# A change to a kernel

A Trainium2 kernel in raw Bass. Each change is traced through the code before it is run; then its result is given, and at the end why.

## The inputs

From the reference program:

~~~python
D_MODEL = 1024
BATCH = 1
SEQ = 256
DEPTH = 1
CHUNK = 64
Q_BLOCK = 128
SSM_WIDTH = D_MODEL // 2
SSM_GROUP = 16
SSM_GROUPS = SSM_WIDTH // SSM_GROUP
SSM_STATE = 64
ATT_HEADS = 4
ATT_SUB_DIM = 64
ATT_V_DIM = 2 * ATT_SUB_DIM
ATT_QK_WIDTH = ATT_HEADS * 2 * ATT_SUB_DIM
ATT_V_WIDTH = ATT_HEADS * ATT_V_DIM
IN_WIDTH = SSM_WIDTH + 2 * ATT_QK_WIDTH + ATT_V_WIDTH + 2 * D_MODEL
N_EXPERTS = 32
TOP_K = 4
D_EXPERT = D_MODEL
SWIGLU_ALPHA = 1.702
SWIGLU_LIMIT = 7.0
MOE_BLOCK = 256
RMS_EPS = 1e-6
kernel_name = "hybrid_s5_diffattn_moe_block"
~~~

The reference program's inputs, by name, type and shape:

~~~text
x: float32 [1, 256, 1024]
norm1_g: float32 [1, 1024]
w_in: float32 [1, 1024, 4096]
b_gate: float32 [1, 2048]
ssm_a_re: float32 [1, 32, 64]
ssm_a_im: float32 [1, 32, 64]
ssm_log_dt: float32 [1, 32]
ssm_b_re: float32 [1, 32, 64, 16]
ssm_b_im: float32 [1, 32, 64, 16]
ssm_c_re: float32 [1, 32, 16, 64]
ssm_c_im: float32 [1, 32, 16, 64]
ssm_d: float32 [1, 512]
ssm_w_glu: float32 [1, 512, 512]
ssm_b_glu: float32 [1, 512]
q_norm_g: float32 [1, 64]
k_norm_g: float32 [1, 64]
lambda_q1: float32 [1, 64]
lambda_k1: float32 [1, 64]
lambda_q2: float32 [1, 64]
lambda_k2: float32 [1, 64]
subln_g: float32 [1, 128]
w_proj_ssm: float32 [1, 512, 1024]
w_proj_att: float32 [1, 512, 1024]
w_out: float32 [1, 1024, 1024]
norm2_g: float32 [1, 1024]
w_router: float32 [1, 1024, 32]
b_router: float32 [1, 32]
w_up: float32 [1, 32, 1024, 2048]
b_up: float32 [1, 32, 2048]
w_down: float32 [1, 32, 1024, 1024]
b_down: float32 [1, 32, 1024]
~~~

## The kernel

This version passes the check below. Parts that the changes do not touch are left out, as marked.

~~~python
import math
from contextlib import ExitStack
import concourse.bass as bass
from concourse import mybir
ALU = mybir.AluOpType
ACT = mybir.ActivationFunctionType
F32 = mybir.dt.float32
I32 = mybir.dt.int32
U32 = mybir.dt.uint32
AX = mybir.AxisListType.X
P = 128
D = 1024
TOK = 256
TT = TOK // P
KT = D // P
G, PS, H = 32, 64, 16
GG = G // 2
S = G * H
L = P // H
NC = TOK // L
HEADS, SUB = 4, 64
AW = HEADS * 2 * SUB
WIN = S + 3 * AW + 2 * D
CHUNK = 64
E, TOPK = 32, 4
SLOTS = 64
EXTRA = TOK * TOPK // (SLOTS + 1)
TURN = E // 2
ALPHA, LIMIT, EPS = 1.702, 7.0, 1e-6
LAMBDA_INIT = 0.8 - 0.6 * math.exp(0.0)
BIG = 1e30
ROUND = 1.5 * 2.0 ** 23
TWO_PI_1 = 6.28125
TWO_PI_2 = 0.0019350051879882812
TWO_PI_3 = 2 * math.pi - TWO_PI_1 - TWO_PI_2
PIECE = 256
PIECES = 25
LC = 3 * E
RING = 3
SEMS = """diag scale_ps ident a_in c_in b_in vec_in d_in lam_in dve_step pool_step x_sq x_var x_rs xn xT_ps xT dt aT_in
 aT_ps cT_ps trig sincos win_t cp_ready u_sb dram_out u_back q_sq v_sb qk_var qk_rs qk_tm wT_ps wT_sb
 kk_ps kk_sb kk_d m_zero m_in cp_zero U_ps U_sb st_ps st_sb sT_ps s_prev y_ps y_sb yT_ps gelu_sq
 gelu_w gelu_s yT glu_ps glu_s yg gate_sb qkT_ps qkT kz_fill score smax prob lam_e lam_n wt w_ps
# ... lines 44 to 50 stand in the diff
        KB = 256
        arena = ctx.enter_context(nc.sbuf_tensor("arena", [P, 207 * KB], F32))
        u_dram = nc.dram_tensor("u_scratch", (TOK, S), F32, kind="Internal").ap()
        table_dram = nc.dram_tensor("table_scratch", (P, 3), I32, kind="Internal").ap()
        def at(kb, *dims):
            n = 1
            for d in dims:
                n *= d
            o = int(kb * KB)
            v = arena[:, o:o + n]
            names = "abcd"[:len(dims)]
            if len(dims) > 1:
                v = v.rearrange(f"p ({' '.join(names)}) -> p {' '.join(names)}",
                                **{k: d for k, d in zip(names, dims)})
            return v
        UT, DT = KT // 2, KT // 4
        SHARED = UT - 2
        ORDER = (SHARED, *range(SHARED), SHARED + 1)
        ORDER_0 = (0, 2, 1, 3)
        ORDER_LAST = (*range(SHARED, UT), *range(SHARED))
        up_w = [[at(16 * j, 2, 2, D) for j in range(UT)] for _ in range(2)]
        up_w[1][SHARED:] = [at(kb, 2, 2, D) for kb in (104, 160)]
        dn_w = [[at(kb, 4, D) for kb in (64, 80)], [at(kb, 4, D) for kb in (176, 120)]]
        CW = 9 * H
        CR = at(0, GG, 2, CW)
# ... lines 76 to 87 left out
        wg = at(68, 4, 4, P)
# ... lines 89 to 130 left out
        iota = at(201.5, 5 * SLOTS)
# ... lines 132 to 153 left out
        lamv = sm(33, 8)
        subg = sm(41, 1)
        qg = sm(42, 1)
        kg = sm(43, 1)
        dts = sm(44, 2)
        pa = sm(48, 4, GG)
        tr = sm(112, 6, GG)
        mg = sm(208, 2, GG)
        qv = sm(240, 2, TT, 8)
        smx = sm(272, 2, 2)
        nmx = sm(276, 2, 2)
        rsum = sm(280, 2, 2)
        rinv = sm(284, 2, 2)
        warm = sm(288, 1)
        hv = sm(454, TT)
        hrs = sm(456, TT)
        g2 = sm(458, KT)
        g2_rows = sm(466, KT)
        xs_right = sm(474, 1)
        e8r, e8i = sm(290, GG), sm(306, GG)
        cfr, cfi = sm(322, GG), sm(338, GG)
        t16 = [sm(354 + 16 * i, GG) for i in range(6)]
        natA = at(158, 4, P)
        lamrow = at(198, 4, SUB)
# ... lines 178 to 185 stand in the diff
        lin_t = at(138, 4 * P)
# ... lines 187 to 193 stand in the diff
        selg = at(197.5, TT, SLOTS)
        R1 = at(192, TT * E)
        wr = at(193, KT, LC)
        brb = at(196, E)
        one_k = at(196.25, TT, E, TOPK)
        gw_k = at(148, TT, E, TOPK)
        lg = at(202.75, TT, E)
        top_v = at(203, TT, 8)
        top_w = at(203.25, TT, 8)
        gw = at(203.5, TT, 2, E)
        rank = at(149, TT, E)
        cnt = at(204, E)
        ovf = at(204.125, E)
        ovt = at(204.25, E)
        cum = at(204.375, E)
        before = at(204.5, E)
        tabf = at(204.625, 16)
        gwT = at(148, TOK)
        h_junk = at(198, 512)
        iota_e = at(197.25, E)
        xrow = at(198, 4 * P)
        table_row = at(150, 3 * P).bitcast(I32)
        top_i = at(203.375, TT * 8).bitcast(U32).rearrange("p (t n) -> p t n", t=TT)
        table_i = at(203.4375, 4).bitcast(I32)
        B = [ctx.enter_context(nc.psum_tensor(f"bank{i}", [P, 512], F32)) for i in range(8)]
# ... lines 219 to 222 left out
        up_in = [[ctx.enter_context(nc.semaphore(f"up{i}_in")) for i in range(UT)]] * 2
        up_in[1] = up_in[0][:SHARED] + [ctx.enter_context(nc.semaphore(f"up{i}_in_odd")) for i in range(SHARED, UT)]
        dn_in = [[ctx.enter_context(nc.semaphore(f"dn{i}_in_{parity}")) for i in range(DT)]
                 for parity in ("even", "odd")]
# ... lines 227 to 259 left out
        w_up, w_dn, b_up = a["w_up"][0], a["w_down"][0], a["b_up"][0]
# ... lines 261 to 265 left out
        def _(sp):
            def load_up_tile(b, e, parity, j):
                sp.dma_start(up_w[parity][j],
                             w_up[bass.ds(e, 1), 2 * P * j:2 * P * (j + 1), :]
                             .rearrange("o (p r) (h n) -> p (o r) h n", r=2, h=2)).then_inc(up_in[parity][j], 16)
            def load_dn(b, e, parity, j):
                sp.dma_start(dn_w[parity][j],
                             w_dn[bass.ds(e, 1), 4 * P * j:4 * P * (j + 1), :]
                             .rearrange("o (p r) n -> p (o r) n", p=P)).then_inc(dn_in[parity][j], 16)
            for t in range(TT):
                sp.dma_start(hx[:, t, :], a["x"][0, P * t:P * t + P, :]).then_inc(x_in[t], 16)
            for dst, src in piece(0):
                sp.dma_start(dst, src).then_inc(slot_in[0], 16)
# ... lines 279 to 285 left out
            for i in (*range(21), PIECES - 1, *range(21, PIECES - 1)):
# ... lines 287 to 299 left out
                if i > 0:
                    for dst, src in piece(i):
                        sp.dma_start(dst, src).then_inc(arrived, 16)
# ... lines 303 to 310 left out
                        sp.dma_start(lamrow[:, n, :], a[name][0:1, :].to_broadcast([P, SUB]))\
                          .then_inc(s["lam_in"], 16)
                if i == 4:
                    skip = a["ssm_d"][0:1, :].rearrange("o (i q n) -> o q i n", i=4, q=4)
                    for q in range(4):
                        sp.dma_start(dB[32 * q:32 * q + 32].rearrange("p i t h -> p i (t h)"),
                                     skip[:, q].to_broadcast([32, 4, 2 * H])).then_inc(s["d_in"], 16)
                if i == 5:
                    sp.dma_start(bgate, a["b_gate"][0].rearrange("(n p) -> p n", p=P),
                                 allow_slow_non_contiguous=True).then_inc(s["vec_in"], 16)
                    sp.dma_start(subg, a["subln_g"][0].rearrange("(p o) -> p o", o=1)).then_inc(s["vec_in"], 16)
                if i == 6:
                    for t in range(4):
                        sp.dma_start(bglu[32 * t:32 * t + 32],
                                     a["ssm_b_glu"][0][P * t:P * t + P].rearrange("(q r) -> r q", q=4),
                                     allow_slow_non_contiguous=True).then_inc(s["vec_in"], 16)
                if i == 7:
                    for t in range(2):
                        for dst, name in ((qg, "q_norm_g"), (kg, "k_norm_g")):
                            sp.dma_start(dst[64 * t:64 * t + 64], a[name][0].rearrange("(p o) -> p o", o=1))\
                              .then_inc(s["vec_in"], 16)
                if i == 16:
                    sp.wait_ge(s["y_ps"], 1)
                    sp.wait_ge(s["yT_ps"], 2)
                for k in ups_after.get(i, ()):
# ... lines 336 to 342 stand in the diff
            for q in range(4):
                sp.dma_start(bup[E * q:E * q + E], b_up[:, 512 * q:512 * q + 512]).then_inc(bup_in, 16)
# ... lines 345 to 350 stand in the diff
                    load_up_tile(b, e, parity, k)
            def load_ahead(b, e, parity):
                sp.wait_ge(s["up_used"], UT * b - UT)
                for k in range(SHARED, UT):
                    load_up_tile(b, e, parity, k)
            def load_downs(b, e, parity):
                for j in range(DT):
                    sp.wait_ge(s["dn_used"], DT * b - 2 * DT + j + 1)
# ... lines 359 to 371 stand in the diff
                    load_up_tile(1, 1, 1, j)
# ... lines 373 to 382 stand in the diff
                load_ahead(b + 1, after, 1)
                load_downs(b + 1, after, 1)
                load_up(b + 1, after_up, 1)
                load_ahead(b + 2, later, 0)
                load_downs(b + 2, later, 0)
            load_up(TURN, expert_of(TURN), 0)
            load_ahead(TURN + 1, expert_of(TURN + 1), 1)
            with sp.Fori(TURN + 1, last_b, 2) as b:
                this, after, later = expert_of(b), expert_of(b + 1), expert_of(b + 2)
                after_up = expert_of(b + 1)
                load_up(b, this, 1)
                load_downs(b, this, 1)
                load_ahead(b + 1, after, 0)
                load_up(b + 1, after_up, 0)
                load_downs(b + 1, after, 0)
                load_ahead(b + 2, later, 1)
            last = expert_of(last_b)
            sp.wait_ge(s["up_used"], UT * last_b - UT + ORDER_LAST.index(0) + 1)
            load_up_tile(last_b, last, 1, 0)
            sp.wait_ge(s["up_used"], UT * last_b - UT + ORDER_LAST.index(1) + 1)
            for r, arrived in enumerate((s["up_tail"], up_in[1][1])):
                sp.dma_start(up_w[1][1][:, r], w_up[bass.ds(last, 1), 2 * P:4 * P, :]
                             .rearrange("o (p r) (h n) -> r p (o h) n", r=2, h=2)[r]).then_inc(arrived, 16)
            sp.wait_ge(s["dn_used"], DT * last_b - 2 * DT + 1)
            load_dn(last_b, last, 1, 0)
            sp.wait_ge(s["dn_used"], DT * last_b - 2 * DT + 2)
            for half, arrived in enumerate((s["dn_tail"], dn_in[1][1])):
# ... lines 410 to 418 left out
        def _(pool):
# ... lines 420 to 424 left out
            pool.memset(warm, 0.0).then_inc(s["warm"], 1)
            pool.wait_ge(s["warm"], 1)
# ... lines 427 to 447 left out
            pool.iota(iota, pattern=[[1, 5 * SLOTS]], base=1, channel_multiplier=0,
# ... lines 449 to 491 left out
            pool.wait_ge(s["lg_ps"], 2)
            for n in range(2):
                pool.dma_start(bdn[E * n:E * n + E, :], a["b_down"][0][:, 512 * n:512 * n + 512]).then_inc(s["bd_in"], 16)
            pool.memset(iota[:, 4 * SLOTS:], 4.0 * TOK).then_inc(s["loop_z"], 1)
# ... lines 496 to 501 left out
        def _(pe):
# ... lines 503 to 507 left out
            def transposes(jobs):
                for dst, src in jobs:
                    last = pe.transpose(dst, src, ident[0:src.shape[0], 0:src.shape[0]])
# ... lines 511 to 543 left out
            for i in range(2, 8):
                if i == 4:
                    pe.wait_ge(s["cT"], 1)
                for t in range(TT):
                    z_piece(i, xnT, 2 * (i // 2) + t, t)
            def gate_tile(n):
# ... lines 550 to 558 left out
                last.then_inc(s["gate_ps"] if n % 2 == 0 else piece_used, 1)
# ... lines 560 to 664 left out
            def glu():
                pe.wait_ge(s["wg"], 1)
                pe.wait_ge(s["yT"], 2)
                for q2 in range(4):
                    for q in range(4):
                        last = pe.matmul(B[q2 // 2][:, TOK * (q2 % 2):TOK * (q2 % 2) + TOK],
                                         wg[:, q, q2, :],
# ... lines 672 to 697 left out
            for n in range(KT):
# ... lines 699 to 702 left out
                if n == 4:
                    pe.wait_ge(s["o_read"], 2)
# ... lines 705 to 727 left out
            def up_bias(b, banks=(0, 1)):
                pe.wait_ge(bup_in, 64)
                pe.wait_ge(s["bsel"], b + 1)
                for n in banks:
                    for h in range(2):
                        rows = slice(E * (2 * h + n), E * (2 * h + n) + E)
                        last = pe.matmul(B[n][64 * h:64 * h + 64, :], bsel[rows, :], bup[rows, :],
# ... lines 735 to 750 left out
            def logits(t, half):
# ... lines 752 to 758 left out
                if half == 1:
                    last.then_inc(s["lg_ps"], 1)
            def ranks(t):
                o = B[6]
                pe.wait_ge(s["routed"], t + 1)
# ... lines 764 to 775 left out
            for t in range(TT):
                for i in range(21, PIECES):
                    piece_arrived(i)
                    c = i - 21
                    if t == 1 and c >= 2:
                        for half in range(2):
# ... lines 782 to 787 left out
                            if c == 3:
                                last.then_inc(s["out_ps"], 1)
# ... lines 790 to 799 left out
                    if c % 2 == 1:
                        last.then_inc(s["out_ps"], 1)
# ... lines 802 to 807 left out
            def gather_first(t, columns=range(2)):
                pe.wait_ge(s["sel"], t + 1)
                for j in columns:
# ... lines 811 to 814 left out
                    if t == TT - 1:
                        last.then_inc(s["first_rows"], 1)
            def turn_first(j):
                pe.wait_ge(s["row_right"] if j else s["row_left"], 1)
# ... lines 819 to 836 left out
                last.then_inc(s["xr_ps"], 1)
            def turn_rows(nth):
                pe.wait_ge(s["xrow"], nth - 1)
                transposes([(B[2][:, P * j:P * j + P], xrow[:, P * j:P * j + P]) for j in range(4)])\
                    .then_inc(s["xg_ps"], 1)
            def scatter(tokens=range(TT), turned=swT, last=False):
                for t in tokens:
                    for n in range(2):
                        r = slice(64 * n, 64 * n + 64)
                        product = pe.matmul(B[4 + 2 * t + n][:, :], turned[r, t, :], y_s[r, :], start=False,
                                            stop=last, skip_group_check=True)
                        if last:
                            product.then_inc(s["summed"], 1)
            def turn_selection(b):
                pe.wait_ge(s["dsel"], b + 1)
                transposes([(B[3][:, P * t:P * t + P], selw[:, t, :]) for t in range(TT)])\
                    .then_inc(s["swt_ps"], 1)
            def turn_weights():
                pe.wait_ge(s["gw"], 1)
                transposes([(B[3][0:2 * E, P * t:P * t + P], gw[:, t].rearrange("p n e -> p (n e)")) for t in range(TT)]).then_inc(s["gT_ps"], 1)
            def weighted_biases():
                pe.wait_ge(s["gT"], 1)
                pe.wait_ge(s["bd_in"], 32)
                for t in range(TT):
                    for n in range(2):
# ... lines 862 to 868 stand in the diff
                    if first and j == 1:
                        pe.wait_ge(s["xg"], 2)
# ... lines 871 to 881 stand in the diff
                    for r, n in (by_bank if j == order[-1] else by_row):
                        if last_block and j == order[-1] and (r, n) == (1, 0):
# ... lines 884 to 890 stand in the diff
                            last.then_inc(s["row_used"], 1)
                        if j == order[-1] and (r, n) == (1, 0):
                            last.then_inc(s["up_half"], 1)
                    last.then_inc(s["up_used"], 1)
                    if last_block and j == order[1]:
                        pe.wait_ge(s["ysb"], b)
                        turn_selection(b)
                    if first and j == ORDER_0[1]:
                        turn_weights()
                if first:
                    pe.wait_ge(s["gT"], 1)
                elif last_block:
                    scatter(tokens=(0,))
                else:
                    pe.wait_ge(s["ysb"], b)
                    scatter()
                if not last_block:
                    turn_selection(b)
                    gather(b + 2)
                pe.wait_ge(s["act"], b + 1)
                pe.wait_ge(s["swT"], b + 1)
                transposes([(B[3][:, P * j:P * j + P], act_s[:, P * j:P * j + P]) for j in range(4)])\
                    .then_inc(s["aT2_ps"], 1)
                if last_block:
                    scatter(tokens=(1,))
                if not last_block:
                    pe.wait_ge(s["glu_sb"], 2 * b + 2)
                    up_bias(b + 1)
                    turn_rows(b + 2)
                pe.wait_ge(s["aT2"], b + 1)
                for k in range(KT):
                    if last_block and k == KT - 4:
                        pe.wait_ge(s["dn_tail"], 16)
# ... lines 924 to 930 stand in the diff
                        last.then_inc(s["dn_used"], 1)
                if first:
                    weighted_biases()
            gather_first(1)
            counts()
            turn_first(0)
            turn_first(1)
            expert_block(0, 0, first=True)
# ... lines 939 to 945 stand in the diff
            expert_block(last_b - 1, 0, next_to_last=True)
            expert_block(last_b, 1, last_block=True)
            pe.wait_ge(s["ysb"], fourth_last + 4)
            scatter(turned=swT_last, last=True)
        @block.scalar
        def _(act):
            act.dma_start(g1, a["norm1_g"][0].rearrange("(k p) -> p k", p=P),
                          allow_slow_non_contiguous=True).then_inc(s["g1_in"], 16)
            act.wait_ge(s["warm"], 1)
            act.activation(warm, warm, ACT.Sqrt)
            for t in range(TT):
                act.wait_ge(x_in[t], 16)
                act.activation(x_junk[:, t, :], hx[:, t, :], ACT.Square, accum_out=xs[:, t:t + 1])\
                    .then_inc(s["x_sq"], 1)
                act.wait_ge(s["x_var"], t + 1)
                act.activation(xr[:, t:t + 1], xs[:, t:t + 1], ACT.Sqrt).then_inc(s["x_rs"], 1)
            act.wait_ge(s["a_in"], 48)
            act.activation(dts[0:GG], dts[0:GG], ACT.Exp).then_inc(s["dt"], 1)
            b_raw = [(dst, src[0].rearrange("(g t) p h -> (t p) g h", t=2))
                     for dst, src in ((br_raw, a["ssm_b_re"]), (bi_raw, a["ssm_b_im"]))]
            act.dma_start(b_raw[0][0], b_raw[0][1]).then_inc(s["b_in"], 16)
            act.wait_ge(s["scale_ps"], 1)
            act.activation(x_scale, B[7][:, 0:TOK], ACT.Copy).then_inc(s["x_rs"], 1)
            act.wait_ge(s["trig"], 1)
# ... lines 970 to 974 left out
            for t in range(TT):
                act.wait_ge(piece_used, 2)
                act.activation(u_tm[:, t, :], B[t][:, :], ACT.Copy, scale=xr[:, t:t + 1]).then_inc(s["u_sb"], 1)
            act.wait_ge(s["lam_e"], 1)
            act.activation(lamv[:, 0:2], lamv[:, 2:4], ACT.Exp).then_inc(s["lam_n"], 1)
            for n, dst in enumerate((q_tm, k_tm)):
                act.wait_ge(piece_used, 4 + 2 * n)
                for t in range(TT):
                    act.activation(dst[:, t, :], B[2 + 2 * n + t][:, :], ACT.Square)\
                        .then_inc(s["q_sq"], 1)
            act.wait_ge(piece_used, 8)
            for t in range(TT):
                act.activation(v_tm[:, t, :], B[6 + t][:, :], ACT.Copy).then_inc(s["v_sb"], 1)
# ... lines 988 to 990 left out
            def gate(n):
                if n % 2 == 0:
                    act.wait_ge(s["gate_ps"], n // 2 + 1)
# ... lines 994 to 999 left out
            for f in range(8):
                act.wait_ge(s["wT_ps"], f + 1)
                act.activation(WIN_M[:, 2 * f:2 * f + 2].rearrange("p a b c -> p (a b c)"),
                               B[4 + f % 4][:, :], ACT.Copy).then_inc(s["wT_sb"], 1)
            act.wait_ge(s["u_back"], 64)
            act.activation(uc2.rearrange("p r s h -> p s r h"), uc.rearrange("p s (r h) -> p s r h", h=H),
                           ACT.Copy).then_inc(s["u_turn"], 1)
            for f in range(2):
                act.wait_ge(s["kk_ps"], f + 1)
                act.activation(KK[:, 2 * f:2 * f + 2].rearrange("p a b c -> p (a b c)"),
                               B[4 + f][:, :], ACT.Copy).then_inc(s["kk_sb"], 1)
            for m in range(2):
                act.wait_ge(s["U_ps"], m + 1)
                act.activation(U[:, 4 * m:4 * m + 4].rearrange("p a b c -> p (a b c)"),
                               B[6 + m][:, :], ACT.Copy).then_inc(s["U_sb"], 1)
            for m in range(2):
                act.wait_ge(s["st_ps"], m + 1)
                act.activation(S_sb[:, 2 * m:2 * m + 2].rearrange("p a b c -> p (a b c)"),
                               B[6 + m][:, :], ACT.Copy).then_inc(s["st_sb"], 1)
            for n in (2, 3, 4):
                gate(n)
            def chunk_outputs():
                for m in range(2):
                    act.wait_ge(s["y_ps"], m + 1)
                    for i in range(2):
                        act.activation(Y_sb[:, :, 2 * m + i].rearrange("p t g h -> p g t h"),
                                       B[6 + m][:, 256 * i:256 * i + 256]
                                       .rearrange("p (g t h) -> p g t h", g=2, h=H),
                                       ACT.Copy).then_inc(s["y_sb"], 1)
# ... lines 1029 to 1043 left out
            def turned(u):
# ... lines 1045 to 1048 left out
                act.activation(wTs[:, u % 2, 0:t + 1, :].rearrange("p a b -> p (a b)"),
                               B[2 + u % 2][:, 0:P * (t + 1)], ACT.Copy).then_inc(s["w_sb"], 1)
            def turned_w_glu():
                act.wait_ge(s["y_ps"], 2)
                act.wait_ge(slot_in[16 % RING], 16 * sum(len(piece(j)) for j in range(16 % RING, 17, RING)))
                for q in range(4):
                    last = act.activation(wg[:, q].rearrange("p c (t r) -> p c t r", t=4),
                                          pv(16)[:, q, :].rearrange("p (t c r) -> p c t r", t=4, c=4), ACT.Copy)
                last.then_inc(s["wg"], 1)
# ... lines 1058 to 1104 left out
            def h_turned(t, half):
                act.wait_ge(s["hT_ps"], 2 * t + half + 1)
                if t == 1:
                    act.wait_ge(s["lg_ps"], 1)
                act.activation(hT[:, 4 * half:4 * half + 4, :],
                               B[4 + half][:, :].rearrange("p (k n) -> p k n", k=4),
                               ACT.Copy).then_inc(s["hT"], 1)
# ... lines 1112 to 1121 left out
            for quarter, total in enumerate((xs2[:, 1, 1:2], xs_right)):
# ... lines 1123 to 1127 left out
                act.activation(hT[:, 4 + 2 * quarter:6 + 2 * quarter, :],
                               B[1 if quarter else 5][:, 0:256].rearrange("p (k n) -> p k n", k=2),
                               ACT.Copy).then_inc(s["hT"], 1)
            h_scale(1)
            act.wait_ge(s["first_rows"], 1)
            act.activation(xrow.rearrange("q (j r p) -> q j r p", j=2, r=2)[:, 0],
                           B[2][:, 0:256].rearrange("q (p r) -> q r p", r=2), ACT.Copy).then_inc(s["row_left"], 1)
            act.wait_ge(s["top_e"], 1)
            for t in range(TT):
                act.activation(top_w[:, t, 0:TOPK], top_v[:, t, 0:TOPK], ACT.Exp,
                               bias=xs[:, t:t + 1], accum_out=xr[:, t:t + 1]).then_inc(s["top_x"], 1)
            def gathered_rows(nth):
                act.wait_ge(s["xr_ps"], nth - 1)
                act.activation(xrow.rearrange("q (j r p) -> q j r p", j=2, r=2),
                               B[2][:, :].rearrange("q (j p r) -> q j r p", j=2, r=2), ACT.Copy).then_inc(s["xrow"], 1)
            def selection_turned(b, home):
                act.wait_ge(s["swt_ps"], b + 1)
                act.activation(home.rearrange("p a b -> p (a b)"), B[3][:, 0:2 * P], ACT.Copy).then_inc(s["swT"], 1)
            def expert_block(b, last_block=False):
                if last_block:
                    selection_turned(b, swT_last)
                for n in range(2):
                    act.wait_ge(s["glu_sb"], 2 * b + n + 1)
                    act.activation(part(sig_t, n), part(glu_t, n), ACT.Sigmoid, scale=ALPHA).then_inc(s["sig"], 1)
                if not last_block:
# ... lines 1153 to 1159 stand in the diff
            act.wait_ge(s["loop_z"], 1)
            expert_block(0)
            act.wait_ge(s["table_in"], 16)
            fourth_last = act.value_load(table_row[0:1, 2:3], min_val=E - 4, max_val=E + EXTRA - 3)
            last_b = fourth_last + 3
            with act.Fori(1, last_b) as b:
                expert_block(b)
            expert_block(last_b, last_block=True)
        @block.vector
        def _(dve):
            steps = [0]
            def link(ins):
                steps[0] += 1
                ins.then_inc(s["dve_step"], 1)
                dve.wait_ge(s["dve_step"], steps[0])
            TTo, TS, STT = dve.tensor_tensor, dve.tensor_scalar, dve.scalar_tensor_tensor
            def turned(t, half):
                dve.wait_ge(s["xT_ps"], 2 * t + half + 1)
                TTo(xT[:, 4 * half:4 * half + 4, P * t:P * t + P],
                    B[2 * t + half][:, :].rearrange("p (k n) -> p k n", k=4),
                    g1[:, 4 * half:4 * half + 4].unsqueeze(2).to_broadcast([P, 4, P]), ALU.mult)\
                    .then_inc(s["xT"], 1)
            dve.wait_ge(s["g1_in"], 16)
            for t in range(TT):
# ... lines 1184 to 1212 left out
            for ri, dst in enumerate((cTr, cTi)):
                dve.wait_ge(s["cT_ps"], ri + 1)
                v = B[5 + ri][:, :].rearrange("p (g t h) -> p g t h", t=2, h=H)
                for t in range(2):
                    last = dve.tensor_copy(dst[64 * t:64 * t + 64], v[64 * t:64 * t + 64, :, t, :])
            last.then_inc(s["cT"], 1)
            dve.wait_ge(s["cT"], 1)
# ... lines 1220 to 1304 left out
            for n, dst in enumerate((q_tm, k_tm)):
                for t in range(TT):
                    TTo(dst[:, t, :].rearrange("p (g d) -> p g d", d=SUB),
# ... lines 1308 to 1341 left out
            for n, (dst, gain) in enumerate(((qz, qg), (kz, kg))):
                for t in range(TT):
                    dve.wait_ge(s["qkT_ps"], 2 * n + t + 1)
                    for sub in range(2):
                        o = slice(64 * sub, 64 * sub + 64)
                        last = TS(dst[o, sub, :, P * t:P * t + P],
# ... lines 1348 to 1372 left out
            def rows_of(e):
                TS(bsel, ones[:, 0:SLOTS], e_rows[:, bass.ds(e, 1)], None, ALU.mult).then_inc(s["bsel"], 1)
# ... lines 1375 to 1415 left out
            for m in range(2):
                dve.wait_ge(s["o_ms"], m + 1)
                TS(o_rs[:, 2 * m:2 * m + 2, :].rearrange("p a b -> p (a b)"), B[2 + m][:, :],
                   1.0 / P, EPS, ALU.mult, ALU.add).then_inc(s["o_read"], 1)
            dve.wait_ge(s["o_read"], 2)
            dve.reciprocal(o_rs, o_rs).then_inc(s["o_var"], 1)
            link(TS(lamv[:, 5:6], subg, 1.0 - LAMBDA_INIT, None, ALU.mult))
            dve.wait_ge(s["o_rs"], 1)
            for m in range(2):
                last = STT(oT[:, 2 * m:2 * m + 2, :].rearrange("p a b -> p (a b)"), B[4 + m][:, :],
                           lamv[:, 5:6], o_rs[:, 2 * m:2 * m + 2, :].rearrange("p a b -> p (a b)"),
                           ALU.mult, ALU.mult)
            last.then_inc(s["oT"], 1)
            gf = gates.rearrange("p n t -> p (n t)")
            mf = mixT.rearrange("p n t -> p (n t)")
            for f in range(4):
                if f % 2 == 0:
                    dve.wait_ge(s["ps_ssm"], f // 2 + 1)
                else:
                    dve.wait_ge(piece_used, 18 + f // 2)
                last = TTo(mf[:, 512 * f:512 * f + 512], B[f][:, :], gf[:, 512 * f:512 * f + 512], ALU.mult)
            link(last)
            for f in range(4):
                if f % 2 == 0:
                    dve.wait_ge(s["ps_att"], f // 2 + 1)
                else:
                    dve.wait_ge(piece_used, 20 + f // 2)
                m = mtmp[:, f % 2, :]
                link(TTo(m, B[4 + f][:, :], gf[:, 2048 + 512 * f:2048 + 512 * f + 512], ALU.mult))
# ... lines 1445 to 1451 stand in the diff
            def h_add(t, n):
                dve.wait_ge(s["out_ps"], 2 * t + n + 1)
                TTo(hx[:, t, 512 * n:512 * n + 512], hx[:, t, 512 * n:512 * n + 512],
                    B[2 * t + n][:, :], ALU.add).then_inc(s["h"], 1)
            def h_add_quarter(quarter):
                c = 256 * quarter
                dve.wait_ge(s["out_ps"], 4 + quarter)
                TTo(hx[:, 1, 512 + c:768 + c], hx[:, 1, 512 + c:768 + c], B[0 if quarter else 3][:, 0:256], ALU.add)\
                    .then_inc(s["h"], 1)
            def h_variance(t):
                v = hv[:, t:t + 1]
                dve.wait_ge(s["h_sq"], 2 * t + 2)
                link(TTo(v, xs2[:, t, 0:1], xs2[:, t, 1:2], ALU.add))
                if t == 1:
                    dve.wait_ge(s["h_sq"], 5)
                    link(TTo(v, v, xs_right, ALU.add))
                link(TS(v, v, 1.0 / D, EPS, ALU.mult, ALU.add))
                dve.reciprocal(v, v).then_inc(s["h_var"], 1)
            def best_of(t):
                dve.wait_ge(s["lg_ps"], t + 1)
                dve.wait_ge(s["h_rs"], t + 1)
                link(STT(lg[:, t, :], B[6 + t][:, 0:E], hrs[:, t:t + 1], brb, ALU.mult, ALU.add))
                link(dve.max(top_v[:, t, :], lg[:, t, :]))
                link(dve.max_index(top_i[:, t, :], top_v[:, t, :], lg[:, t, :]))
                link(TTo(one_k[:, t], iota_e.unsqueeze(2).to_broadcast([P, E, TOPK]),
                         top_i[:, t, 0:TOPK].unsqueeze(1).to_broadcast([P, E, TOPK]), ALU.is_equal))
# ... lines 1478 to 1483 stand in the diff
                dve.wait_ge(s["rk_ps"], t + 1)
                STT(rank[:, t], B[6][:, E * t:E * t + E], 1.0, R1[:, E * t:E * t + E], ALU.add, ALU.mult)\
                    .then_inc(s["rank"], 1)
                dve.wait_ge(s["rank"], t + 1)
                TS(selg[:, t, :], iota[:, 0:SLOTS], rank[:, t, 0:1], hrs[:, t:t + 1], ALU.is_equal, ALU.mult)\
                    .then_inc(s["sel"], 1)
            best_of(0)
            ranked(0)
            h_add_quarter(0)
            h_add_quarter(1)
            h_variance(1)
            best_of(1)
            ranked(1)
            TS(xs, top_v[:, :, 0], -1.0, None, ALU.mult).then_inc(s["top_e"], 1)
            def one_hot(dst, e, first, weighted):
                copies = 2 if weighted else 1
                for t in range(TT):
                    last = TS(dst[:, t, :].rearrange("p (d n) -> p d n", d=copies),
                              iota[:, bass.ds(first, SLOTS)].unsqueeze(1).to_broadcast([P, copies, SLOTS]),
                              rank[:, t, bass.ds(e, 1)],
                              gw[:, t, 0, bass.ds(e, 1)] if weighted else hrs[:, t:t + 1],
                              ALU.is_equal, ALU.mult)
                return last
            def gathered(nth):
                dve.wait_ge(s["xg_ps"], nth + 1)
                TTo(xg.rearrange("p (n j) c -> p j n c", n=2),
                    B[2][:, :].rearrange("p (j n c) -> p j n c", j=4, n=2),
                    g2_rows.rearrange("p (n j) -> p j n", n=2).unsqueeze(3).to_broadcast([P, 4, 2, SLOTS]),
                    ALU.mult).then_inc(s["xg"], 1)
            def expert_block(b, this, after):
                if this is None:
                    dve.wait_ge(s["xg_ps"], 2)
                else:
                    dve.wait_ge(s["xr_ps"], b)
                if this is not None:
                    one_hot(selw, *this, True).then_inc(s["dsel"], 1)
                if after is not None:
                    one_hot(selg, *after, False).then_inc(s["sel"], 1)
                    dve.wait_ge(s["bup_used"], b + 1)
                    rows_of(after[0])
                for n in range(2):
                    if n == 0:
                        dve.wait_ge(s["up_half"], b + 1)
                    else:
                        dve.wait_ge(s["up_used"], UT * b + UT)
                    v = B[n][:, :].rearrange("p (j r two) -> p two r j", r=4, two=2)
                    TS(part(glu_t, n), v[:, 0], LIMIT, None, ALU.min)
                    TS(part(lin_t, n), v[:, 1], LIMIT, -LIMIT, ALU.min, ALU.max).then_inc(s["glu_sb"], 1)
                    dve.wait_ge(s["glu_sb"], 2 * b + n + 1)
                    STT(part(lin_t, n), part(lin_t, n), 1.0, part(glu_t, n), ALU.add, ALU.mult)\
                        .then_inc(s["gated"], 1)
                for n in range(2):
                    dve.wait_ge(s["gated"], 2 * b + n + 1)
                    dve.wait_ge(s["sig"], 2 * b + n + 1)
                    last = TTo(part(act_s, n), part(lin_t, n), part(sig_t, n), ALU.mult)
                last.then_inc(s["act"], 1)
                if after is not None:
                    gathered(b + 2)
            dve.wait_ge(s["first_rows"], 2)
            dve.tensor_copy(xrow.rearrange("q (j r p) -> q j r p", j=2, r=2)[:, 1],
                            B[3][:, 0:256].rearrange("q (p r) -> q r p", r=2)).then_inc(s["row_right"], 1)
            for j in range(2):
                dve.wait_ge(s["xg_ps"], j + 1)
                TTo(xg.rearrange("p (n j r) c -> p j r n c", n=2, j=2)[:, j],
                    B[2 + j][:, 0:256].rearrange("p (r n c) -> p r n c", r=2, n=2),
                    g2_rows.rearrange("p (n j r) -> p j r n", n=2, j=2)[:, j].unsqueeze(3)
                    .to_broadcast([P, 2, 2, SLOTS]), ALU.mult).then_inc(s["xg"], 1)
# ... lines 1551 to 1566 left out
            link(TS(ovf, cnt, float(SLOTS), None, ALU.is_gt))
            link(STT(ovf, cnt, 2.0 * SLOTS, ovf, ALU.is_gt, ALU.add))
            link(STT(ovf, cnt, 3.0 * SLOTS, ovf, ALU.is_gt, ALU.add))
# ... lines 1570 to 1577 left out
            link(TS(tabf[:, 5:6], tabf[:, 0:1], float(E), 4.0 * SLOTS, ALU.is_ge, ALU.mult))
            link(TS(tabf[:, 0:1], tabf[:, 0:1], float(E - 1), None, ALU.min))
            link(TTo(tabf[:, 1:2], iop, tabf[:, 1:2], ALU.subtract))
            link(TS(tabf[:, 1:2], tabf[:, 1:2], 1.0, float(SLOTS), ALU.add, ALU.mult))
            link(TS(tabf[:, 3:4], tabf[:, 3:4], -1.0, 1.0, ALU.mult, ALU.add))
            link(TTo(tabf[:, 1:2], tabf[:, 1:2], tabf[:, 3:4], ALU.mult))
            link(TS(tabf[:, 1:2], tabf[:, 1:2], 0.0, 3.0 * SLOTS, ALU.max, ALU.min))
# ... lines 1585 to 1593 left out
            expert_block(0, None, (1, 0))
            dve.wait_ge(s["table_in"], 16)
            fourth_last = dve.value_load(table_row[0:1, 2:3], min_val=E - 4, max_val=E + EXTRA - 3)
            last_b = fourth_last + 3
            def entry(b):
                return [dve.value_load(table_row[0:1, bass.ds(3 * b + n, 1)], min_val=0, max_val=m)
                        for n, m in ((0, E - 1), (1, 4 * SLOTS))]
            with dve.Fori(1, last_b) as b:
                expert_block(b, entry(b), entry(b + 1))
            expert_block(last_b, entry(last_b), None)
# ... lines 1604 to 1608 left out
_INS = ["x", "norm1_g", "w_in", "b_gate", "ssm_a_re", "ssm_a_im", "ssm_log_dt", "ssm_b_re", "ssm_b_im",
        "ssm_c_re", "ssm_c_im", "ssm_d", "ssm_w_glu", "ssm_b_glu", "q_norm_g", "k_norm_g", "lambda_q1",
        "lambda_k1", "lambda_q2", "lambda_k2", "subln_g", "w_proj_ssm", "w_proj_att", "w_out", "norm2_g",
        "w_router", "b_router", "w_up", "b_up", "w_down", "b_down"]
# ... lines 1613 to 1626 left out
~~~

## The check

Each version is built for the chip and then run in the instruction-level simulator with its race detector on. The run must end, and the outputs must be finite and agree with the reference within bounds. A version can fail by a data race, a semaphore race, a deadlock, NaN or inf, wrong values, a read of memory that it has not written, or a refusal by the build. The simulator fills memory that was never written with NaN and refuses most reads of bytes that still belong to an earlier tile.

## Change 1, to the kernel above

~~~diff
--- before.py
+++ after.py
@@ -44,7 +44,7 @@
  w_sb oT_ps o_sq o_ms o_var o_rs oT ps_ssm ps_att mixed h h_sq h_var h_rs wr_g hT_ps hT lg_ps top_e
  top_x gw rk_ps gT_ps gT bd_in bsel table_in table sel xr_ps xrow xg_ps xg swt_ps swT glu_sb
  sig act aT2_ps aT2 ysb summed up_used dn_used bup_used dsel fin fin_out wr_in loop_z u_turn
- up_tail dn_tail wg gated first_rows row_left row_right cT g1_in gate_ps out_ps rank routed o_read row_used up_half warm""".split()
+ ahead_in up_tail dn_tail wg gated first_rows row_left row_right cT g1_in gate_ps out_ps rank routed o_read row_used up_half warm""".split()
 def mixer_and_experts(nc, a, out):
     ctx = ExitStack()
     with ctx:
@@ -178,8 +178,9 @@
         hT = at(152, KT, P)
         def part(tile, n):
             return tile.rearrange("p (r n j) -> p n r j", r=4, n=2)[:, n]
+        ahead_row = [at(152, 512), at(154, 512), at(144, 512), at(158, 512)]
         bup = at(156, 512)
-        bsel = at(158, SLOTS)
+        bsel = at(149.25, SLOTS)
         bdn = at(194, 512)
         xg = at(192, KT, SLOTS)
         glu_t = at(136, 4 * P)
@@ -187,7 +188,8 @@
         act_s = lin_t
         sig_t = at(140, 4 * P)
         actT = at(142, 4, 2, SLOTS)
-        y_s = at(144, 4 * P)
+        actT_last = at(144, 4, 2, SLOTS)
+        y_s = at(142, 4 * P)
         selw = at(146, TT, P)
         swT = at(147, TT, P)
         swT_last = at(148, TT, P)
@@ -336,7 +338,13 @@
                     load_up_tile(0, 0, 0, k)
                 for j in downs_after.get(i, ()):
                     load_dn(0, 0, 0, j)
+            def load_row(dst, e, r):
+                return sp.dma_start(dst, w_up[e, 0:2 * P, :].rearrange("(p r) (h n) -> r p h n", r=2, h=2)[r])
+            def load_ahead_part(q):
+                sp.dma_start(ahead_row[q], w_up[1, 0:2 * P, 512 * q:512 * q + 512]
+                             .rearrange("(p r) n -> r p n", r=2)[0]).then_inc(s["ahead_in"], 16)
             sp.wait_ge(s["mixed"], 4)
+            load_ahead_part(3)
             load_up_tile(1, 1, 1, SHARED + 1)
             load_dn(1, 1, 1, 0)
             sp.wait_ge(s["out_ps"], 3)
@@ -345,6 +353,10 @@
             load_dn(1, 1, 1, 1)
             sp.wait_ge(s["out_ps"], 5)
             load_up_tile(1, 1, 1, SHARED)
+            load_ahead_part(2)
+            sp.wait_ge(s["lg_ps"], 2)
+            for q in range(2):
+                load_ahead_part(q)
             def load_up(b, e, parity, order=ORDER):
                 for k in range(SHARED):
                     sp.wait_ge(s["up_used"], UT * b - UT + order.index(k) + 1)
@@ -359,13 +371,10 @@
                     load_dn(b, e, parity, j)
             def expert_of(b):
                 return sp.value_load(table_row[0:1, bass.ds(3 * b, 1)], min_val=0, max_val=E - 1)
-            for r in range(2):
-                if r == 0:
-                    sp.wait_ge(s["row_used"], 1)
-                else:
-                    sp.wait_ge(s["up_used"], 1)
-                sp.dma_start(up_w[1][0][:, r], w_up[1, 0:2 * P, :].rearrange("(p r) (h n) -> r p h n", r=2, h=2)[r])\
-                    .then_inc(up_in[1][0], 16)
+            sp.wait_ge(s["row_used"], 1)
+            load_row(up_w[1][0][:, 0], 1, 1).then_inc(s["ahead_in"], 16)
+            sp.wait_ge(s["up_used"], 1)
+            load_row(up_w[0][0][:, 1], 2, 1).then_inc(up_in[0][0], 16)
             for nth, j in enumerate(ORDER_0[1:]):
                 sp.wait_ge(s["up_used"], nth + 2)
                 if j < SHARED:
@@ -373,10 +382,19 @@
                 else:
                     load_up_tile(2, 2, 0, j)
             load_downs(2, 2, 0)
+            sp.wait_ge(s["up_used"], UT + ORDER.index(0) + 1)
+            load_row(up_w[0][0][:, 0], 2, 0).then_inc(up_in[0][0], 16)
+            sp.wait_ge(s["up_used"], UT + ORDER.index(1) + 1)
+            load_up_tile(2, 2, 0, 1)
+            load_ahead(3, 3, 1)
+            load_downs(3, 3, 1)
+            load_up(3, 3, 1)
+            load_ahead(4, 4, 0)
+            load_downs(4, 4, 0)
             sp.wait_ge(s["table_in"], 16)
             fourth_last = sp.value_load(table_row[0:1, 2:3], min_val=E - 4, max_val=E + EXTRA - 3)
             last_b = fourth_last + 3
-            with sp.Fori(2, TURN, 2) as b:
+            with sp.Fori(4, TURN, 2) as b:
                 this, after, later = expert_of(b), expert_of(b + 1), expert_of(b + 2)
                 after_up = expert_of(b + 1)
                 load_up(b, this, 0)
@@ -862,7 +880,7 @@
                         rows = slice(E * n, E * n + E)
                         pe.matmul(B[4 + 2 * t + n][:, :], gwT[rows, P * t:P * t + P], bdn[rows, :],
                                   start=True, stop=False, skip_group_check=True)
-            def expert_block(b, parity, first=False, next_to_last=False, last_block=False):
+            def expert_block(b, parity, first=False, ahead=False, next_to_last=False, last_block=False):
                 pe.wait_ge(s["xg"], 1 if first else b + 2)
                 order = ORDER_0 if first else ORDER_LAST if last_block or next_to_last else ORDER
                 for j in order:
@@ -871,11 +889,18 @@
                     if last_block and j == order[-1]:
                         pass
                     elif j < SHARED:
-                        pe.wait_ge(up_in[parity][j], 16 * b + (32 if j == 0 and not first else 16))
+                        if ahead and j == 0:
+                            pe.wait_ge(s["ahead_in"], 80)
+                        else:
+                            pe.wait_ge(up_in[parity][j], 16 * b + 16)
                     else:
                         pe.wait_ge(up_in[parity][j], 8 * b + (8 if parity else 16))
                     by_row = [(r, n) for r in range(2) for n in range(2)]
                     by_bank = [(r, n) for n in range(2) for r in range(2)]
+                    rows = [[up_w[parity][j][:, r, q // 2, 512 * (q % 2):512 * (q % 2) + 512] for q in range(4)]
+                            for r in range(2)]
+                    if ahead and j == 0:
+                        rows = [ahead_row, rows[0]]
                     if last_block and j == order[-1]:
                         by_bank = by_row
                         pe.wait_ge(s["up_tail"], 16)
@@ -884,7 +909,7 @@
                             pe.wait_ge(up_in[parity][j], 16 * b + 16)
                         for h in range(2):
                             last = pe.matmul(B[n][64 * h:64 * h + 64, :], xg[:, 2 * j + r, :],
-                                             up_w[parity][j][:, r, h, 512 * n:512 * n + 512],
+                                             rows[r][2 * h + n],
                                              start=False, stop=(j == order[-1] and r == 1),
                                              skip_group_check=True)
                         if first and j == 0 and (r, n) == by_row[1]:
@@ -924,7 +949,7 @@
                     elif k % 4 == 0 or (last_block and k == KT - 2):
                         pe.wait_ge(dn_in[parity][k // 4], 8 * b + (8 if parity else 16))
                     for n in range(2):
-                        last = pe.matmul(B[3][64 * n:64 * n + 64, :], actT[:, k % 4, k // 4, :],
+                        last = pe.matmul(B[3][64 * n:64 * n + 64, :], (actT_last if last_block else actT)[:, k % 4, k // 4, :],
                                          dn_w[parity][k // 4][:, k % 4, 512 * n:512 * n + 512],
                                          start=(k == 0), stop=(k == KT - 1), skip_group_check=True)
                     if k % 4 == 3:
@@ -939,7 +964,9 @@
             pe.wait_ge(s["table_in"], 16)
             fourth_last = pe.value_load(table_row[0:1, 2:3], min_val=E - 4, max_val=E + EXTRA - 3)
             last_b = fourth_last + 3
-            with pe.Fori(1, last_b - 2, 2) as b:
+            expert_block(1, 1, ahead=True)
+            expert_block(2, 0)
+            with pe.Fori(3, last_b - 2, 2) as b:
                 expert_block(b, 1)
                 expert_block(b + 1, 0)
             expert_block(last_b - 2, 1)
@@ -1153,7 +1180,7 @@
                     selection_turned(b, swT)
                     gathered_rows(b + 2)
                 act.wait_ge(s["aT2_ps"], b + 1)
-                act.activation(actT.rearrange("p a b c -> p (a b c)"), B[3][:, :], ACT.Copy)\
+                act.activation((actT_last if last_block else actT).rearrange("p a b c -> p (a b c)"), B[3][:, :], ACT.Copy)\
                     .then_inc(s["aT2"], 1)
                 act.wait_ge(s["dn_used"], DT * b + DT)
                 act.activation(y_s, B[3][:, :], ACT.Copy).then_inc(s["ysb"], 1)
@@ -1445,7 +1472,6 @@
                 TTo(mf[:, 512 * f:512 * f + 512], mf[:, 512 * f:512 * f + 512], m, ALU.add)\
                     .then_inc(s["mixed"], 1)
             dve.wait_ge(s["mixed"], 4)
-            rows_of(0)
             dve.wait_ge(s["wr_in"], 64)
             TTo(wr[:, :, 0:E], wr[:, :, 0:E], g2.unsqueeze(2).to_broadcast([P, KT, E]), ALU.mult)\
                 .then_inc(s["wr_g"], 1)
@@ -1478,6 +1504,7 @@
                 dve.tensor_reduce(R1[:, E * t:E * t + E], one_k[:, t], AX, ALU.add).then_inc(s["routed"], 1)
             h_add(0, 0)
             h_add(0, 1)
+            rows_of(0)
             h_variance(0)
             h_add(1, 0)
             def ranked(t):
~~~

### Trace

1. The diff, in order:
   - `SEMS` gains `ahead_in`.
   - `ahead_row` is new: four 2 KiB tiles at 152, 154, 144 and 158. `bsel` moves from 158 to 149.25.
   - `actT_last` is new at 144, and `y_s` moves from 144 to 142, onto `actT`.
   - SP gains `load_row` and `load_ahead_part`, with parts 3, 2, 0 and 1 issued after `mixed` 4, `out_ps` 5 and `lg_ps` 2.
   - SP's half-tile loads at block 0 change, blocks 2 to 4 are peeled, and the loop starts at 4.
   - PE gets the `ahead` flag, new waits on tile 0, a `rows` table, `actT_last`, and a loop peeled by two blocks.
   - ACT writes `actT_last` in the last block.
   - DVE's `rows_of(0)` moves after `h_add(0, 1)`.

2. Constants: UT = 4, DT = 2, SHARED = 2, `ORDER` = (2,0,1,3), `ORDER_0` = (0,2,1,3). Physically `up_w[0][0]` and `up_w[1][0]` are both 0..16 KiB. Its `[:, 0]` is 0..8 and its `[:, 1]` is 8..16.

3. Does block 1 get the right data? `load_ahead_part(q)` takes expert 1, rows 0:256, columns 512q.., `"(p r) n -> r p n"[0]`, so r = 0. The old operand for (r,h,n) held columns 1024h + 512n, and `rows[r][2 * h + n]` gives q = 2h+n, column 512(2h+n). These agree. For r = 1, `rows = [ahead_row, rows[0]]` selects `up_w[1][0][:, 0]`, which `load_row(up_w[1][0][:, 0], 1, 1)` fills with expert 1, r = 1. The matching `xg[:, 2 * j + r, :]` is unchanged, and each slice is [128,512] as before. Values agree.

4. Is the `ahead_in` count complete? Four parts give 64 and the row gives 16, total 80, and PE waits for 80. Five DMAs share the semaphore, but 80 is the full sum, so no partial landing satisfies it.

5. `up_in[0][0]`: block 0 brings it to 16. Block 1 adds nothing and does not wait on it. Block 2 adds two rows, 48, and waits for 16*2+16 = 48. Block 3 reaches 64 and waits for 64. Every later block adds 16; in block 31 the wait is 512 = 16 + 32 + 29*16. The old constant 32 came from the extra half load at block 1, so its removal is consistent. Tile 1: block 1 is still loaded in the `ORDER_0[1:]` loop (32, waits 32), and block 2 is the peeled `load_up_tile(2, 2, 0, 1)` (48, waits 48).

6. Are the halves overwritten too soon? `row_used` 1 is raised at block 0, j = 0, `by_row[1]` = (0,1), so both banks of r = 0 have been read before 0..8 is refilled. `up_used` 1 marks block 0 tile 0 finished, before 8..16 takes expert 2's r = 1. Block 1 reads only 0..8 of that tile, so 8..16 may already hold expert 2. Expert 2's r = 0 waits for `UT + ORDER.index(0) + 1` = 6, which is block 1's second tile, j = 0. Tile 1 waits for 7, the third tile, j = 1. Both match what `load_up(2, ...)` would wait for: 4*2-4+1+1 and 4*2-4+2+1.

7. Peeled SP loop: the rest of the old b = 2 trip is ahead 3, downs 3, up 3, ahead 4, downs 4. The peel issues exactly these. The loop then runs 4, 6, .., 14 and ends with ahead and downs for 16, and `load_up(TURN, ...)` follows as before. Are experts 3 and 4 fixed? The table is formed in partly omitted lines. The printed ones clip the expert to E-1 and multiply the slot offset by 1 minus a flag. The old code already loads experts 1 and 2 without the table, which fits entries below E being the identity; the forming lines are left out.

8. PE peel: blocks 1 and 2, then `Fori(3, last_b - 2, 2)`. For `last_b` = 31 the trips are 3, .., 27, covering blocks 3 to 28, then 29, 30 and 31. No block is lost or doubled. Parities 1, 0 match the data placement. The down waits 8b+8 (odd) and 8b+16 (even) give 16 and 32 for blocks 1 and 2, the same counts.

9. `y_s` on `actT`, 142..144. ACT writes `y_s` after `dn_used >= DT * b + DT`, when every down matmul of block b has read `actT`. In block b+1, PE issues `scatter()` before the transposes that raise `aT2_ps`, and ACT writes `actT` only after that count. The Trainium skill (the TensorE page) states that matmuls complete in program order, so the reads of `y_s` are over. Does the last block break this? There `scatter(tokens=(1,))` follows the transposes and would meet ACT's write. That write now goes to `actT_last` at 144, and PE's down matmuls read the same name under the same condition. ACT's later `y_s` write waits for the downs, which follow the scatter on PE. Closed.

10. `actT_last` at 144 shares bytes with `ahead_row[2]`. That row is last read in block 1, thirty blocks before the write, with the waits `aT2_ps` and `up_used` between. Closed.

11. `ahead_row[0]` and `[1]` fill 152..156, the bytes of `hT` (8*128 floats = 4 KiB). SP waits for `lg_ps` 2. `last.then_inc(s["lg_ps"], 1)` sits on half 1, so count 2 follows both logits groups, the readers of `hT`. PE's wait for `hT` has by then covered ACT's writes. Can this SP wait deadlock? It stands before SP's `row_used` wait, and PE raises `lg_ps` 2 before block 0, whose own tiles were requested earlier in SP's stream. Closed. `bup` at 156..158 is untouched by any part.

12. `ahead_row[3]` at 158..160 after `mixed` 4: the printed tenant is `natA`, set up for the state-space part. The old `bsel` used only 158..158.25 there. `ahead_row[2]` at 144..146 after `out_ps` 5: the old tenant `y_s` is first written in block 0 and has moved. Other tenants of either range would be in omitted map lines, so those cannot be closed further.

13. `bsel` at 149.25..149.5: `rank` is 64 floats, 149..149.25; `gwT`, `gw_k` and `swT_last` end at 149; `table_row` begins at 150. No printed late tile overlaps. DVE now writes it after `out_ps` 2. Whether mixer data lies there for the t = 1 output matmuls is in the omitted map. Later rewrites keep `dve.wait_ge(s["bup_used"], b + 1)`.

14. Does the later `rows_of(0)` starve PE? `up_bias(0)` waits for `bsel` 1 and writes B[0] and B[1]. The t = 0 outputs occupy those banks until `h_add(0, 0)` and `h_add(0, 1)` read them, so the bias must follow those reads anyway. `rows_of(0)` comes directly behind them, needing only `out_ps` 2. No cycle appears. DVE's next instruction does not read `bsel`, and PE goes through the semaphore.

15. Weighing: counts, peels, halves and the `y_s` alias all close. The riskiest new access is the refill of 0..16 KiB in halves with two experts' rows. It is closed by `sp.wait_ge(s["up_used"], UT + ORDER.index(0) + 1)` and the 80 and 48 counts. What remains is the early tenancy of 144..146, 149.25 and 158..160 in omitted lines; a conflict there would show as a data race. The printed lines give no fault, so the forecast is a pass.

Verdict before the run: it passes the check (chance of passing: 82 in 100).

### Result

The version passed the check. It also gave the right result on a Trainium2 chip.

## Why change 1 passed

A near version failed with a data race:

~~~text
RaceCondition: Single-core race (core 0)
WRITE(arena) without proper synchronization with prior op READ(arena) which is PE instruction #2850, but this WRITE is only synchronized with PE instructions through #2849.
Prior Instruction I-2344 :  PE Matmult out=[dt.float32@bank6_set:[[512, 128], [1, 512]]] in=[dt.float32@arena_set+36352:[[52992, 64], [1, 512]], dt.float32@arena_set+37760:[[52992, 64], [1, 128]]] start_tensor_calc=False stop_tensor_calc=False tile_size=(64, 128) tile_position=(0, 0) 
[cut]
~~~

From that version to this one:

~~~diff
--- before.py
+++ after.py
@@ -189,4 +189,5 @@
         sig_t = at(140, 4 * P)
         actT = at(142, 4, 2, SLOTS)
+        actT_last = at(144, 4, 2, SLOTS)
         y_s = at(142, 4 * P)
         selw = at(146, TT, P)
@@ -949,5 +950,5 @@
                         pe.wait_ge(dn_in[parity][k // 4], 8 * b + (8 if parity else 16))
                     for n in range(2):
-                        last = pe.matmul(B[3][64 * n:64 * n + 64, :], actT[:, k % 4, k // 4, :],
+                        last = pe.matmul(B[3][64 * n:64 * n + 64, :], (actT_last if last_block else actT)[:, k % 4, k // 4, :],
                                          dn_w[parity][k // 4][:, k % 4, 512 * n:512 * n + 512],
                                          start=(k == 0), stop=(k == KT - 1), skip_group_check=True)
@@ -1180,5 +1181,5 @@
                     gathered_rows(b + 2)
                 act.wait_ge(s["aT2_ps"], b + 1)
-                act.activation(actT.rearrange("p a b c -> p (a b c)"), B[3][:, :], ACT.Copy)\
+                act.activation((actT_last if last_block else actT).rearrange("p a b c -> p (a b c)"), B[3][:, :], ACT.Copy)\
                     .then_inc(s["aT2"], 1)
                 act.wait_ge(s["dn_used"], DT * b + DT)
~~~

The riskiest place is the overlay of `y_s` on `actT`, both now `at(142, ...)`. In a middle block it is safe by code order. PE issues `scatter()`, which reads `y_s`, before the transposes that raise `aT2_ps`, and ACT writes `actT` only after `act.wait_ge(s["aT2_ps"], b + 1)`. PE matmuls complete in program order, as the Trainium skill states.

The last block splits the scatter. `scatter(tokens=(1,))` is issued after those transposes, so `aT2_ps` does not cover its reads of `y_s`. The line `actT_last = at(144, 4, 2, SLOTS)`, used by both ACT and the down matmuls, keeps ACT's write out of 142 to 144.

The near version lacked it. In its message the read offset 36352 is 142 * 256, which is `y_s`. Offset 37760 is 147.5 * 256, which is `swT` for token tile 1. The output bank 6 is `B[4 + 2 * t + n]` with t = 1 and n = 0. That is the first matmul of the late scatter. The write is synchronized only through PE #2849 while the read is #2850. The message does not name the writer. The repair moves only one write, ACT's last-block copy into `actT`, and the race is gone, so that copy is the writer; #2849 is likely the last transpose.

ACT's later `y_s` write waits for `dn_used`, raised by down matmuls that PE issues after the scatter.

The trace in hindsight. The forecast was right. Step 9 decided it: it found that `scatter(tokens=(1,))` follows the transposes and that the write "now goes to `actT_last` at 144", which is the read that the near version's message names and the write that the repair moves. Recounted: 16 + 32 + 29*16 = 512; 64 + 16 = 80; the peeled waits are 6 and 7. Step 15 called the refill of 0..16 KiB the riskiest access; the near run points to step 9's overlay instead. Steps 7, 12 and 13 rested on left-out table and map lines, and step 11 partly on the left-out body of `logits`. The simulator pass reports no conflict at 144, 149.25, 152 to 156 or 158 in that run; the correct chip run agrees in result but does not prove the ordering.

To carry over. When a buffer is laid over another, check every variant of the block for a read issued after the semaphore that releases the new writer. Here only the last block, with its split scatter, needed a separate buffer.
